# A change to a kernel

A Trainium2 kernel in raw Bass. Each change is traced through the code before it is run; then its result is given, and at the end why.

## The inputs

From the reference program:

~~~python
D_MODEL = 1024
BATCH = 1
SEQ = 1024
DEPTH = 1
CTX_LEN = 256
GRID_W = 64
A_HEADS = 4
A_HEAD_DIM = 128
A_WIDTH = A_HEADS * A_HEAD_DIM
A_CHUNK = 64
B_GROUPS = 4
B_GROUP_DIM = 128
B_WIDTH = B_GROUPS * B_GROUP_DIM
C_GROUPS = 4
C_GROUP_DIM = 128
C_WIDTH = C_GROUPS * C_GROUP_DIM
SGU_CHUNK = 128
ROWS_PER_CHUNK = SGU_CHUNK // GRID_W
N_BRANCH = 3
A_IN = 4 * A_WIDTH
IN_COLS = A_IN + A_WIDTH + B_WIDTH + 2 * C_WIDTH + N_BRANCH * D_MODEL
N_EXPERTS = 16
D_EXPERT = 1024
CAPACITY_FACTOR = 2
EPS = 1e-6
LB_FLOOR = 1e-20
kernel_name = 'hybrid_hgrn2_fourier_sgu_ecmoe_diffusion_block'
_drawn_inputs = setup_inputs
def setup_inputs(seed: int = 0) -> dict:
    key = jax.random.key(seed)
    ks = jax.random.split(key, 18)
    nrm = lambda k, shape, s: jax.random.normal(k, shape, jnp.float32) * s
    return {
        'x': nrm(ks[0], (BATCH, SEQ, D_MODEL), 1.0),
        'c': nrm(ks[1], (BATCH, D_MODEL), 1.0),
        'ctx': nrm(ks[2], (BATCH, CTX_LEN, D_MODEL), 1.0),
        'c_ctx': nrm(ks[3], (D_MODEL,), 1.0),
        'ada_w': nrm(ks[4], (DEPTH, D_MODEL, 6 * D_MODEL), 0.5 * D_MODEL ** -0.5),
        'ada_b': nrm(ks[5], (DEPTH, 6 * D_MODEL), 0.02),
        'norm_w': 1.0 + nrm(ks[6], (DEPTH, 4, D_MODEL), 0.05),
        'w_in': nrm(ks[7], (DEPTH, D_MODEL, IN_COLS), D_MODEL ** -0.5),
        'hgrn_lb_raw': nrm(ks[8], (2, DEPTH, A_WIDTH), 0.5),
        'hgrn_gnorm_w': 1.0 + nrm(ks[9], (DEPTH, A_HEAD_DIM), 0.05),
        'sgu_w': nrm(ks[10], (DEPTH, C_GROUPS, SGU_CHUNK, SGU_CHUNK), SGU_CHUNK ** -0.5),
        'sgu_b': 1.0 + nrm(ks[11], (DEPTH, C_GROUPS, SGU_CHUNK), 0.05),
        'sgu_norm_w': 1.0 + nrm(ks[12], (DEPTH, C_GROUPS, C_GROUP_DIM), 0.05),
        'w_branch': nrm(ks[13], (DEPTH, N_BRANCH, A_WIDTH, D_MODEL), A_WIDTH ** -0.5),
        'w_out': nrm(ks[14], (DEPTH, D_MODEL, D_MODEL), D_MODEL ** -0.5),
        'router_w': nrm(ks[15], (DEPTH, D_MODEL, N_EXPERTS), D_MODEL ** -0.5),
        'exp_w13': nrm(ks[16], (DEPTH, N_EXPERTS, D_MODEL, 2 * D_EXPERT), D_MODEL ** -0.5),
        'exp_w2': nrm(ks[17], (DEPTH, N_EXPERTS, D_EXPERT, D_MODEL), D_EXPERT ** -0.5),
    }
def setup_inputs(seed=0):
    import zlib
    import numpy as np
    out = dict(_drawn_inputs(seed))
    spreads = {}
    factors = {'ctx': 64.0, 'c_ctx': 42.942, 'sgu_b': 2.945, 'sgu_norm_w': 2.947, 'hgrn_gnorm_w': 2.765}
    for name, (base, spread) in spreads.items():
        noise = np.random.default_rng([zlib.crc32(name.encode()), seed]).standard_normal(out[name].shape)
        drawn = base * np.exp(spread * noise) if base else spread * noise
        out[name] = __import__('jax').numpy.asarray(drawn.astype(out[name].dtype))
    for name, factor in factors.items():
        out[name] = (out[name] * factor).astype(out[name].dtype)
    return out
~~~

## The kernel

This version passes the check below. Parts that the changes do not touch are left out, as marked.

~~~python
import math
from contextlib import ExitStack
import numpy as np
import concourse.bass as bass
from concourse import mybir
ALU = mybir.AluOpType
ACT = mybir.ActivationFunctionType
AX = mybir.AxisListType
F32 = mybir.dt.float32
F32R = mybir.dt.float32r
U32 = mybir.dt.uint32
U8 = mybir.dt.uint8
P = 128
D = 1024
T = 1024
TC = 256
H = 4
HD = 128
AW = H * HD
NE = 16
CAP = 2 * T // NE
NK = D // P
NT = T // P
NTC = TC // P
HALF = 512
EPS = 1e-6
# ... lines 27 to 38 stand in the diff
    w = 2 * np.pi / T
    parts = [np.cos(w * ((t * even) % T)), np.sin(w * ((t * even[1:-1]) % T)),
             np.cos(w * ((t * odd) % T)), np.sin(w * ((t * odd) % T))]
# ... lines 42 to 52 left out
        self.banks, self.full, self.sems = banks, full, drained
        self.keys, self.count, self.n = {}, {e: 0 for e in drained}, 0
        self.jobs = []
    def plan(self, key, consumer):
        assert key not in self.keys, key
        self.count[consumer] += 1
        self.keys[key] = self.n
        self.jobs.append((consumer, self.count[consumer]))
        self.n += 1
    def bank(self, key):
        return self.banks[self.keys[key] % len(self.banks)]
# ... lines 64 to 68 left out
    def filled(self, key):
        return self.full, self.keys[key] + 1
    def freed(self, key):
        return self.sems[self.jobs[self.keys[key]][0]]
    def drained(self, key):
        consumer, count = self.jobs[self.keys[key]]
        return self.sems[consumer], count
def schedule():
    steps = [("small",)]
# ... lines 78 to 83 left out
    for h in range(H):
# ... lines 85 to 91 left out
        if h + 1 < H:
            steps += [("prepare", h + 1)]
        steps += [("kv", h), ("out", h)]
# ... lines 95 to 124 stand in the diff
        def sem(name):
            return stack.enter_context(nc.semaphore(name))
        space = -(-nc.sbuf_base // 32) * 32
        sb("fence", [P, 49152])
        AT_H, AT_W, AT_V, AT_OA, AT_A, AT_B = 0, 8192, 20480, 28672, 32768, 40960
# ... lines 130 to 142 stand in the diff
        Gt = r_v[:, NT * AW:].rearrange("p (t n) -> p t n", t=NT)
        oaT = r_oa[:].rearrange("p (h t) -> p h t", h=H)
        U = r_b[:, 7168:8192]
        totals = sb("totals", [P, 2 * NT])
        hb = []
        for r in (r_a, r_b):
            hb.append(dict(X1=r[:, 0:2048].rearrange("p (c a t) -> p c a t", c=NT, a=2),
                           X2=r[:, 2048:4096].rearrange("p (c a t) -> p c a t", c=NT, a=2),
                           F=r[:, 4096:6144],
# ... lines 152 to 156 left out
        zb = r_a[:, 0:4096].rearrange("p (t n) -> p t n", t=NT)
        tdft = r_a[:, 4096:8192].rearrange("p (t n) -> p t n", t=4)
        zfold = [r_b[:, 0:2048].rearrange("p (t n) -> p t n", t=4),
                 r_b[:, 2048:4096].rearrange("p (t n) -> p t n", t=4)]
        AB = r_b[:, 4096:8192].rearrange("p (g e n) -> p g e n", g=4, e=2)
        obT = r_a[:, 0:4096].rearrange("p (g t) -> p g t", g=4)
# ... lines 163 to 175 stand in the diff
        cols = sb("cols", [P, 20])
        gate_add = sb("gate_add", [P, 8])
# ... lines 178 to 180 left out
        csilu = sb("csilu", [P, 2, NK])
# ... lines 182 to 186 left out
        gnorm = sb("gnorm", [P, HD])
# ... lines 188 to 194 left out
        o_sb = sb("o_sb", [P, NT, HD])
# ... lines 196 to 198 left out
        wsraw = o_sb[:, 0:4, :]
        wsT = o_sb[:, 4:8, :]
# ... lines 201 to 212 stand in the diff
        aff = r_b[0:NE, 6144:7168]
        aff2 = r_b[0:NE, 7168:8192]
# ... lines 215 to 235 left out
        banks = [stack.enter_context(nc.psum_tensor(f"bank{i}", [P, 512], F32)) for i in range(8)]
        G = Psum(banks[0:4], sem("g_full"), dict(act=sem("g_drained_act"), dve=sem("g_drained_dve")))
        L = Psum(banks[4:6], sem("l_full"), dict(act=sem("l_drained_act"), dve=sem("l_drained_dve")))
        S2 = Psum(banks[6:8], sem("s_full"), dict(act=sem("s_drained_act"), dve=sem("s_drained_dve")))
        block_jobs = {}
        for st in STEPS:
# ... lines 242 to 266 left out
            elif k in ("dft", "dft2"):
                G.plan(st, "act")
# ... lines 269 to 284 stand in the diff
            elif k == "router":
                G.plan(st + (0,), "dve")
# ... lines 287 to 300 stand in the diff
            before[b] = last_in.get(SLOT[b])
            w_count[b] = w_count.get(before[b], 0) + (48 if b[0] == "z" else 16)
# ... lines 303 to 312 stand in the diff
        x_ready = sem("x_ready")
        kc_ready = sem("kc_ready")
        ctx_done = sem("ctx_done")
        s_ready = sem("s_ready")
        o_ms, o_rs, o_gated, o_ready = (sem(n) for n in ("o_ms", "o_rs", "o_gated", "o_ready"))
        fold_done, vv_done = sem("fold_done"), sem("vv_done")
        v_sq, v_ms, v_rs = sem("v_sq"), sem("v_ms"), sem("v_rs")
# ... lines 320 to 325 stand in the diff
        r_sub, r_exp, r_prob, chosen = (sem(n) for n in ("r_sub", "r_exp", "r_prob", "chosen"))
        vstep, pstep, tick = sem("dve_step"), sem("pool_step"), sem("pool_tick")
        added = sem("added")
# ... lines 329 to 338 left out
        def wcol(b):
            def cut(a, c0, n=HALF):
                return a[:, c0:c0 + n].rearrange("(k p) n -> p k n", p=P)
# ... lines 342 to 357 stand in the diff
            sp.dma_start(small[0:8, :], norm_w[0, 0, :].rearrange("(r n) -> r n", r=8)).then_inc(d_small, 16)
            sp.dma_start(small[8:12, :], sgu_b[0]).then_inc(d_small, 16)
            sp.dma_start(small[12:20, :], hgrn_lb_raw.rearrange("a d (h n) -> (a d h) n", h=H)).then_inc(d_small, 16)
# ... lines 361 to 363 left out
            n_block = [0]
            def load_block():
                i = n_block[0]
                b = BLOCKS[i]
# ... lines 368 to 383 stand in the diff
            load_block()
            for t in range(NTC):
# ... lines 386 to 397 left out
            sp.wait_ge(*S2.filled(("ctx_turn", H - 1)))
            sp.wait_ge(*G.filled(("z", H - 1, "fb", 2)))
# ... lines 400 to 428 stand in the diff
                sp.dma_start(xre[t % 2], x[0, t * P:(t + 1) * P, :]).then_inc(d_xre[t % 2], 16)
                if t >= 1:
# ... lines 431 to 434 left out
            def expert_unit(e, u):
                if u < 8:
                    c0 = (u // 2 % 2) * D + (u // 4) * HALF
                    src, k0 = exp_w13[0, e, :, c0:c0 + HALF], u % 2 * 4
                else:
                    c0 = u % 2 * HALF
                    src, k0 = exp_w2[0, e, :, c0:c0 + HALF], (u - 8) // 2 * 4
# ... lines 442 to 462 left out
        def _(pe):
            def claim(stream, key):
                if stream.reuses(key):
                    pe.wait_ge(*stream.last_drained(key))
                return stream.bank(key)
            def weights(b):
                pe.wait_ge(w_full[SLOT[b]], w_count[b])
                return wslot[SLOT[b]]
            def turn(dst, src, n=P):
                return nc.tensor.transpose(dst, src, ident[0:n, 0:n])
            def tokens_by_cols(bank, w, lhs, t, nk=NK):
                for k in range(nk):
                    mm = nc.tensor.matmul(bank[:], lhs[:, k, t * P:(t + 1) * P], w[:, k, :],
                                          start=(k == 0), stop=(k == nk - 1))
                return mm
            pe.wait_ge(ident_ready, 2)
            for st in STEPS:
# ... lines 480 to 627 left out
                elif kind == "mix":
                    _, g, j = st
# ... lines 630 to 640 left out
                elif kind == "oc_turn":
                    _, g, j = st
                    bank = claim(G, st)
                    pe.wait_ge(*G.drained(("mix", 3, 1)))
                    for t in range(4):
# ... lines 646 to 686 stand in the diff
                    for j in range(2):
                        bank = claim(G, st + (j,))
# ... lines 689 to 771 left out
        @block.scalar
        def _(act):
# ... lines 774 to 779 stand in the diff
            for st in STEPS:
                kind = st[0]
# ... lines 782 to 784 left out
                elif kind == "norm_x":
# ... lines 786 to 788 left out
                    for t in range(nt):
                        nc.scalar.activation(o_sb[:].rearrange("p a b -> p (a b)"), xbuf[g][:, t, :], ACT.Square,
                                             scale=1.0 / math.sqrt(D), accum_out=ss[:, 4 * g + t:4 * g + t + 1]).then_inc(x_ss, 1)
# ... lines 792 to 868 left out
                elif kind == "vv_norm":
                    act.wait_ge(*G.drained(("vv", NT - 1)))
                    for j in range(4):
# ... lines 872 to 874 left out
                        nc.scalar.activation(sq, vg[:, 2 * j:2 * j + 2, :], ACT.Square,
                                             scale=1.0 / math.sqrt(P)).then_inc(vv_sq_ready, 1)
                elif kind == "dft":
                    _, g, par = st
                    bank = take(G, st)
                    nc.scalar.copy(AB[:, g, par, :], bank[:]).then_inc(G.freed(st), 1)
                elif kind == "dft2":
                    _, g, par = st
# ... lines 883 to 887 left out
                elif kind == "mix" and st[1:] == (0, 0):
                    act.wait_ge(ws_t, 1)
                    nc.scalar.copy(wsT, banks[4][:].rearrange("p (c t) -> p c t", c=4)).then_inc(ws_t, 1)
                elif kind == "oc_turn":
# ... lines 892 to 924 stand in the diff
                    t = st[1]
                    bank = take(G, st + (1,))
# ... lines 927 to 990 left out
        def _(dve):
            def take(stream, key):
                dve.wait_ge(*stream.filled(key))
                return stream.bank(key)
            n = [0]
            def step(ins):
# ... lines 997 to 1002 stand in the diff
                if kind == "small":
                    step(nc.vector.tensor_copy(cols[:], take(G, st)[:, 0:20]))
# ... lines 1005 to 1013 left out
                elif kind == "ada_cols":
                    nn = st[1]
# ... lines 1016 to 1129 left out
                elif kind == "dft2":
                    _, g, par = st
# ... lines 1132 to 1141 left out
                elif kind == "mix":
                    _, g, j = st
                    bank = take(G, st)
# ... lines 1145 to 1182 stand in the diff
                    nc.vector.tensor_scalar(ss[:, 16 + t:17 + t], ss[:, t:t + 1], EPS, None, ALU.add).then_inc(y_ms, 1)
                    dve.wait_ge(rows_done, 8)
# ... lines 1185 to 1194 left out
                elif kind == "h2_turn":
                    t = st[1]
                    bank = take(G, st + (0,))
# ... lines 1198 to 1204 stand in the diff
                    dve.sem_inc(G.freed(st + (0,)), 1)
                    dve.sem_inc(r_sub, 1)
# ... lines 1207 to 1275 left out
        def _(pool):
# ... lines 1277 to 1285 left out
            for st in STEPS:
# ... lines 1287 to 1299 left out
                elif kind == "prepare":
                    h = st[1]
                    pool.wait_ge(kc_ready, 2 * (h + 1))
                    for l in range(8):
# ... lines 1304 to 1310 left out
                        ins = nc.gpsimd.tensor_tensor(kb[:, :, 1, :], kb[:, :, 1, :], pair[:, 1, :, 0:1].to_broadcast([P, nb, m]), ALU.mult)
                        if l < 7:
                            ins = nc.gpsimd.tensor_tensor(dst[:, :, 0:nb], pair[:, :, :, 0], pair[:, :, :, 1], ALU.mult)
# ... lines 1314 to 1318 left out
                elif kind == "out":
# ... lines 1320 to 1324 left out
                    pool.wait_ge(*S2.drained(("out", h, 1)))
                    nc.gpsimd.tensor_tensor(o_sb[:], o_sb[:], Gt[:, :, h * HD:(h + 1) * HD], ALU.mult).then_inc(o_gated, 1)
# ... lines 1327 to 1342 stand in the diff
                    pool.wait_ge(x1_ms, t + 1)
                    root(rs[:, 8 + t:9 + t], ss[:, 24 + t:25 + t], 1).then_inc(x1_rs, 1)
# ... lines 1345 to 1401 left out
~~~

## The check

Each version is built for the chip and then run in the instruction-level simulator with its race detector on. The run must end, and the outputs must be finite and agree with the reference within bounds. A version can fail by a data race, a semaphore race, a deadlock, NaN or inf, wrong values, a read of memory that it has not written, or a refusal by the build. The simulator fills memory that was never written with NaN and refuses most reads of bytes that still belong to an earlier tile.

## Change 1, to the kernel above

~~~diff
--- before.py
+++ after.py
@@ -27,12 +27,17 @@
 FLOOR = 1e-20
 LEVELS = 7
 COL = dict(q=0, ff=AW, fb=2 * AW, i=3 * AW, ga=4 * AW, zb=5 * AW, u=6 * AW, v=7 * AW, gate=8 * AW)
-SLOTS = 3
+SLOTS = 2
 BLK = NK * HALF
 UNIT = 4 * HALF
 UNITS = 12
 RAW = 6
 PAIRS = 4
+MERGE = [(b, j) for b in (0, 2, 1) for j in range(NK)]
+PART = 4 * P
+MERGE_UNITS = 3 * len(MERGE)
+RING = 4
+ADA_AT = {NK - 1 + i: i for i in range(16)}
 def dft_tables():
     t = np.arange(T // 2)[:, None].astype(np.float64)
     even, odd = np.arange(0, T // 2 + 1, 2), np.arange(1, T // 2, 2)
@@ -95,30 +100,36 @@
     steps += [("fold",)]
     steps += [("u", t) for t in range(NT)] + [("o_turn", H - 1)] + [("vv", t) for t in range(NT)]
     steps += [("vv_norm",)]
-    steps += [("dft", g, par) for g in range(4) for par in range(2)]
-    steps += [("dft2", g, par) for g in range(4) for par in range(2)]
+    for g in range(4):
+        for par in range(2):
+            steps += [("dft", g, par), ("h_split", 2 * g + par)]
+    for g in range(4):
+        steps += [("dft2", g, 0), ("dft2", g, 1), ("o_split", 0, g)]
     steps += [("mix", g, j) for g in range(4) for j in range(2)]
     steps += [("oc_turn", g, j) for g in range(4) for j in range(2)]
-    steps += [("merge", b, n, t) for b in (0, 2, 1) for n in range(2) for t in range(NT)]
-    steps += [("ada_rows", n) for n in range(8)]
-    steps += [("merged_turn", j, k) for j in range(2) for k in range(NK)]
+    for q, (b, j) in enumerate(MERGE):
+        if j == 0 and q:
+            steps += [("o_split", b, g) for g in range(4)]
+        if q == len(MERGE) - 1:
+            steps += [("out_split", 0), ("out_split", 1)]
+        steps += [("merge", q)]
+        if ADA_AT.get(q - 1, 0) % 2:
+            steps += [("ada_rows", ADA_AT[q - 1] // 2)]
+        if q in ADA_AT:
+            steps += [("ada_sum", ADA_AT[q])]
+    steps += [("m_split", 0), ("out_split", 2), ("out_split", 3), ("m_split", 1)]
     for t in range(NT):
-        steps += [("y", t)] + ([("h2_turn", t - 1)] if t else [])
+        steps += [("y", t)] + ([("m_split", t + 2)] if t + 2 < NT else []) + [("y_norm", t)]
+        steps += [("h2_turn", t - 1)] if t else []
     steps += [("h2_turn", NT - 1), ("router",), ("router_turn",), ("choose",), ("choose_turn",)]
     return steps
 def weight_blocks():
     blocks = [("ada_cols", n) for n in range(4)] + [("v",), ("ga",)] + [("z", h) for h in range(H)]
-    blocks += [("zb",), ("u",), ("vv",)]
-    for b in (0, 2, 1):
-        for n in range(2):
-            blocks += [("gate", b, n), ("branch", b, n)]
-    return blocks + [("ada_rows", n) for n in range(8)] + [("out", n) for n in range(2)]
+    return blocks + [("zb",), ("u",), ("vv",)]
 def build(nc, x, c, ctx_in, c_ctx, ada_w, ada_b, norm_w, w_in, hgrn_lb_raw, hgrn_gnorm_w, sgu_w, sgu_b,
           sgu_norm_w, w_branch, w_out, router_w, exp_w13, exp_w2, token_dft, channel_dft, masks_in, out,
           h2_dram, moe_dram):
     STEPS, BLOCKS = schedule(), weight_blocks()
-    merge_steps = [st for st in STEPS if st[0] == "merge"]
-    merge_index = {st: i for i, st in enumerate(merge_steps)}
     with ExitStack() as stack:
         def sb(name, shape, dt=F32):
             return stack.enter_context(nc.sbuf_tensor(name, shape, dt))
@@ -130,13 +141,13 @@
         def place(name, at, n, dt=F32):
             return nc.alloc_sbuf_tensor_at(name, [P, n], dt, offset=space + 4 * at)
         r_h = place("r_h", AT_H, NK * T)
-        r_w = place("r_w", AT_W, SLOTS * BLK)
+        r_w = place("r_w", AT_W, 3 * BLK)
         r_v = place("r_v", AT_V, 2 * NT * AW)
         r_oa = place("r_oa", AT_OA, H * T)
         r_a = place("r_a", AT_A, 8192)
         r_b = place("r_b", AT_B, 8192)
+        r_c = sb("r_c", [P, NK * TC])
         hT = r_h[:].rearrange("p (k t) -> p k t", k=NK)
-        r_c = sb("r_c", [P, NK * TC])
         hcT = r_c[:].rearrange("p (k t) -> p k t", k=NK)
         wslot = [r_w[:, s * BLK:(s + 1) * BLK].rearrange("p (k n) -> p k n", k=NK) for s in range(SLOTS)]
         V = r_v[:, 0:NT * AW].rearrange("p (t n) -> p t n", t=NT)
@@ -163,13 +174,27 @@
         vg = V
         ug = Gt
         ocT = r_a[:, 4096:8192].rearrange("p (g t) -> p g t", g=4)
-        merged = r_b[:].rearrange("p (t n) -> p t n", t=NT)
-        mT = hT
+        mT = r_b[:].rearrange("p (k t) -> p k t", k=NK)
         rows = r_oa[:].rearrange("p (r n) -> p r n", r=4)
         x1 = r_a[:].rearrange("p (t n) -> p t n", t=NT)
-        h2T = r_v[:].rearrange("p (k t) -> p k t", k=NK)
-        ybuf = [r_b[:, 4096 + 1024 * i:5120 + 1024 * i] for i in range(2)]
-        xre = [r_b[:, 6144 + 1024 * i:7168 + 1024 * i] for i in range(2)]
+        h2T = mT
+        ybuf = [r_v[:, 6144 + 1024 * i:7168 + 1024 * i] for i in range(2)]
+        xre = [r_v[:, 4096 + 1024 * i:5120 + 1024 * i] for i in range(2)]
+        h_hi = place("h_hi", AT_W, NK * T, F32R)[:].rearrange("p (k t) -> p k t", k=NK)
+        h_lo = place("h_lo", AT_H, NK * T, F32R)[:].rearrange("p (k t) -> p k t", k=NK)
+        o_hi = place("o_hi", AT_W + 2 * BLK, H * T, F32R)[:].rearrange("p (k t) -> p k t", k=H)
+        o_lo = [place(f"o_lo{b}", at, H * T, F32R)[:].rearrange("p (k t) -> p k t", k=H)
+                for b, at in enumerate((AT_OA, AT_A, AT_A + 4096))]
+        raw_m = [r_v[:, u * PART:(u + 1) * PART].rearrange("p (k n) -> p k n", k=4) for u in range(RING)]
+        wm = place("wm", AT_V + RING * PART, 2 * RING * PART, F32R)
+        wm_hi = [wm[:, 2 * u * PART:(2 * u + 1) * PART].rearrange("p (k n) -> p k n", k=4) for u in range(RING)]
+        wm_lo = [wm[:, (2 * u + 1) * PART:(2 * u + 2) * PART].rearrange("p (k n) -> p k n", k=4) for u in range(RING)]
+        out_raw = [x.rearrange("p (k n) -> p k n", k=4) for x in (
+            r_a[:, 4096:6144], r_a[:, 6144:8192], r_c[:], r_w[:, 2 * BLK:2 * BLK + 2048])]
+        out_hi = place("out_hi", AT_W, 2 * BLK, F32R)[:].rearrange("p (n k c) -> p n k c", n=2, k=NK)
+        out_lo = place("out_lo", AT_H, 2 * BLK, F32R)[:].rearrange("p (n k c) -> p n k c", n=2, k=NK)
+        mt_hi = place("mt_hi", AT_V, 2 * D, F32R)[:].rearrange("p (s k t) -> p s k t", s=2, k=NK)
+        mt_lo = place("mt_lo", AT_V + 2 * D, 2 * D, F32R)[:].rearrange("p (s k t) -> p s k t", s=2, k=NK)
         ident = sb("ident", [P, P])
         half_pow = sb("half_pow", [P, 32])
         small = sb("small", [20, P])
@@ -201,12 +226,13 @@
         pq = [r_c[:, 512 * i:512 * (i + 1)] for i in range(2)]
         snorm = r_c[:, 1024:1536]
         cdft = r_c[:, 1536:1792]
-        sig = [r_v[:, 512 * i:512 * (i + 1)] for i in range(2)]
-        gated = [r_v[:, 1024 + 512 * i:1536 + 512 * i] for i in range(2)]
-        cbig = r_c[:, 0:NK * P].rearrange("p (k m) -> p k m", k=NK)
-        rowb = r_c[:, NK * P:2 * NK * P]
-        roww = r_v[:, 2048:3072]
-        rw = r_c[:, 1024:1152].rearrange("p (k e) -> p k e", e=NE)
+        sig = [r_v[:, 6144 + 512 * i:6656 + 512 * i] for i in range(2)]
+        gated = [r_v[:, 7168 + 512 * i:7680 + 512 * i] for i in range(2)]
+        ada_part = r_c[:].rearrange("p (k n) -> p k n", k=4)
+        flat = o_sb[:].rearrange("p a b -> p (a b)")
+        ada_bias, norm_row = flat[:, 0:HALF], flat[:, HALF:]
+        ones = gnorm
+        rw = gnorm[:].rearrange("p (k e) -> p k e", e=NE)
         prob = r_b[:, 4480:4608].rearrange("p (t e) -> p t e", e=NE)
         pmax = sb("pmax", [P, NT])
         psumm = sb("psumm", [P, NT])
@@ -269,16 +295,13 @@
             elif k in ("mix", "ada_rows"):
                 G.plan(st, "dve")
             elif k == "merge":
-                G.plan(("gate",) + st[1:], "act")
-                G.plan(("branch",) + st[1:], "dve")
-                block_jobs[("gate",) + st[1:3]] = ("gate",) + st[1:]
-                block_jobs[("branch",) + st[1:3]] = ("branch",) + st[1:]
-            elif k == "merged_turn":
-                G.plan(st, "act" if st[2] % 2 else "dve")
+                for j in range(2):
+                    G.plan(("gate",) + st[1:] + (j,), "act")
+                for j in range(2):
+                    G.plan(("branch",) + st[1:] + (j,), "dve")
             elif k == "y":
                 for n in range(2):
                     G.plan(st + (n,), "act")
-                    block_jobs[("out", n)] = st + (n,)
             elif k == "h2_turn":
                 for j in range(2):
                     G.plan(st + (j,), "act" if j else "dve")
@@ -287,14 +310,13 @@
             elif k in ("router_turn", "choose_turn"):
                 for j in range(2):
                     G.plan(st + (j,), "dve")
-            if k in ("ada_cols", "ada_rows"):
+            if k == "ada_cols":
                 block_jobs[st] = st
             elif k in ("v", "ga", "zb", "u", "vv"):
                 block_jobs[(k,)] = st
             elif k == "z":
                 block_jobs[("z", st[1])] = st
-        first3 = BLOCKS.index(("gate", 0, 0))
-        SLOT = {b: i % 2 if i < first3 else (1, 0, 2)[(i - first3) % 3] for i, b in enumerate(BLOCKS)}
+        SLOT = {b: i % SLOTS for i, b in enumerate(BLOCKS)}
         w_full = [sem(f"w_full{s}") for s in range(SLOTS)]
         w_count, last_in, before = {}, {}, {}
         for b in BLOCKS:
@@ -303,10 +325,10 @@
             last_in[SLOT[b]] = b
         d_small, d_mod, d_row, d_late, d_mask, d_tab, d_ws = (sem(n) for n in ("d_small", "d_mod", "d_row", "d_late", "d_mask", "d_tab", "d_ws"))
         d_x = [sem(f"d_x{g}") for g in range(3)]
-        d_rb, d_rw, d_rt, d_xre = sem("d_rb"), sem("d_rw"), sem("d_rt"), [sem("d_xre0"), sem("d_xre1")]
+        d_xre = [sem("d_xre0"), sem("d_xre1")]
         d_h2, d_zero = [sem("d_h2_0"), sem("d_h2_1")], sem("d_zero")
         ident_ready, pow_ready, zero_ready = sem("ident_ready"), sem("pow_ready"), sem("zero_ready")
-        csilu_ready, cbig_ready = sem("csilu_ready"), sem("cbig_ready")
+        csilu_ready = sem("csilu_ready")
         lb_max, lb_ready = sem("lb_max"), sem("lb_ready")
         x_ss, x_ms, x_rs, x_normed = sem("x_ss"), sem("x_ms"), sem("x_rs"), sem("x_normed")
         ga_gated = sem("ga_gated")
@@ -320,6 +342,12 @@
         ws_t, vv_sq_ready, ob_done = sem("ws_t"), sem("vv_sq_ready"), sem("ob_done")
         merged_done = sem("merged_done")
         rows_done = sem("rows_done")
+        h_hi_done, h_lo_done, o_hi_done, o_lo_done = sem("h_hi_done"), sem("h_lo_done"), sem("o_hi_done"), sem("o_lo_done")
+        m_full = [sem(f"m_full{s}") for s in range(RING)]
+        m_hi_done, m_lo_done, m_used = sem("m_hi_done"), sem("m_lo_done"), sem("m_used")
+        d_ada, d_rows, ones_ready, ada_summed, ada_added = (sem(n) for n in ("d_ada", "d_rows", "ones_ready", "ada_summed", "ada_added"))
+        d_out_w = [sem(f"d_out_w{s}") for s in range(4)]
+        out_hi_done, out_lo_done, mt_hi_done, mt_lo_done = (sem(n) for n in ("out_hi_done", "out_lo_done", "mt_hi_done", "mt_lo_done"))
         y_ss, y_ms, y_rs, x1_done, x1_ss, x1_ms, x1_rs, h2_done = (sem(n) for n in (
             "y_ss", "y_ms", "y_rs", "x1_done", "x1_ss", "x1_ms", "x1_rs", "h2_done"))
         yg = sem("yg")
@@ -342,16 +370,19 @@
             k = b[0]
             if k == "ada_cols":
                 return ada_w[0, :, b[1] * HALF:(b[1] + 1) * HALF].rearrange("(p k) n -> p k n", k=NK)
-            if k == "ada_rows":
-                c0 = 2048 + b[1] * HALF
-                return ada_w[0, :, c0:c0 + HALF].rearrange("(p k) n -> p k n", k=NK)
-            if k == "gate":
-                return cut(w_in[0], COL["gate"] + b[1] * D + b[2] * HALF)
-            if k == "branch":
-                return cut(w_branch[0, b[1]], b[2] * HALF)
-            if k == "out":
-                return cut(w_out[0], b[1] * HALF)
             return cut(w_in[0], COL[{"v": "i", "ga": "ga", "zb": "zb", "u": "u", "vv": "v"}[k]])
+        def merge_unit(i):
+            b, j = MERGE[i // 3]
+            if i % 3 < 2:
+                c0, r0 = COL["gate"] + b * D + j * P, i % 3 * HALF
+                src = w_in[0, r0:r0 + HALF, c0:c0 + P]
+            else:
+                src = w_branch[0, b, :, j * P:(j + 1) * P]
+            return src.rearrange("(k p) n -> p k n", p=P)
+        def unit_used(i):
+            if i % 3 == 0:
+                return m_used, i // 3 + 1
+            return G.filled((("gate", "branch")[i % 3 - 1], i // 3, 1))
         block = stack.enter_context(nc.Block())
         @block.sync
         def _(sp):
@@ -368,16 +399,12 @@
                 n_block[0] += 1
                 if before[b]:
                     sp.wait_ge(*G.filled(block_jobs[before[b]]))
-                elif SLOT[b] == 2:
-                    sp.wait_ge(v_sq, 4)
                 w = wslot[SLOT[b]]
                 if b[0] == "z":
                     for j, name in enumerate(("q", "ff", "fb")):
                         c0 = COL[name] + b[1] * HD
                         sp.dma_start(w[:, :, j * HD:(j + 1) * HD],
                                      w_in[0, :, c0:c0 + HD].rearrange("(k p) n -> p k n", p=P)).then_inc(w_full[SLOT[b]], 16)
-                elif b[0] == "branch":
-                    sp.dma_start(w[:, 0:4, :], wcol(b)).then_inc(w_full[SLOT[b]], 16)
                 else:
                     sp.dma_start(w, wcol(b)).then_inc(w_full[SLOT[b]], 16)
             load_block()
@@ -400,29 +427,45 @@
             sp.dma_start(snorm, sgu_norm_w.rearrange("a g n -> a (g n)").to_broadcast([P, 4 * P])).then_inc(d_late, 16)
             sp.dma_start(cdft, channel_dft).then_inc(d_late, 16)
             sp.dma_start(tdft, token_dft.rearrange("(t p) n -> p t n", p=P)).then_inc(d_tab, 16)
-            for _ in range(4):
+            while n_block[0] < len(BLOCKS):
                 load_block()
             sp.wait_ge(o_ready, 4)
             sp.wait_ge(*S2.filled(("o_turn", H - 1, 1)))
             sp.dma_start(wsraw, sgu_w[0].rearrange("g p q -> p g q")).then_inc(d_ws, 16)
-            for n in range(8):
-                while n_block[0] < BLOCKS.index(("ada_rows", n)) + 1:
-                    load_block()
-                seg, j = n // 2, n % 2
-                if j == 0:
-                    if seg == 0:
-                        sp.wait_ge(merged_done, 4 * NT)
-                    else:
-                        sp.wait_ge(rows_done, 2 * seg)
-                    c0 = 2048 + seg * D
-                    sp.dma_start(rowb, ada_b[0:1, c0:c0 + D].to_broadcast([P, D])).then_inc(d_rb, 16)
-                    nw = {0: 1, 1: 1, 2: 2, 3: 3}[seg]
-                    sp.dma_start(roww, norm_w[0, nw:nw + 1, :].to_broadcast([P, D])).then_inc(d_rb, 16)
-            while n_block[0] < len(BLOCKS):
-                load_block()
-            sp.wait_ge(rows_done, 8)
+            sp.wait_ge(*G.filled(("mix", 3, 1)))
+            for i in range(MERGE_UNITS):
+                if i >= RING:
+                    sp.wait_ge(m_lo_done, i - RING + 1)
+                sp.dma_start(raw_m[i % RING], merge_unit(i)).then_inc(m_full[i % RING], 16)
+                if i % 3 or i // 3 - 1 not in ADA_AT:
+                    continue
+                part = ADA_AT[i // 3 - 1]
+                if part:
+                    sp.wait_ge(ada_added, part)
+                else:
+                    sp.wait_ge(ob_done, 8)
+                n, kh = part // 2, part % 2
+                c0 = 2048 + n * HALF
+                src = ada_w[0, :, c0:c0 + HALF].rearrange("(p k) n -> p k n", k=NK)
+                sp.dma_start(ada_part, src[:, 4 * kh:4 * kh + 4, :]).then_inc(d_ada, 16)
+                if kh:
+                    if n:
+                        sp.wait_ge(rows_done, n)
+                    nw, r0 = (1, 1, 2, 3)[n // 2], n % 2 * HALF
+                    sp.dma_start(ada_bias, ada_b[0:1, c0:c0 + HALF].to_broadcast([P, HALF])).then_inc(d_rows, 16)
+                    sp.dma_start(norm_row, norm_w[0, nw:nw + 1, r0:r0 + HALF].to_broadcast([P, HALF])).then_inc(d_rows, 16)
+            for u in range(4):
+                if u == 0:
+                    sp.wait_ge(*G.filled(("branch", 2 * NK - 1, 1)))
+                elif u == 2:
+                    sp.wait_ge(ada_added, 16)
+                elif u == 3:
+                    sp.wait_ge(*G.filled(("branch", len(MERGE) - 1, 1)))
+                n, kh = u // 2, u % 2
+                sp.dma_start(out_raw[u], w_out[0, kh * HALF:(kh + 1) * HALF, n * HALF:(n + 1) * HALF].rearrange(
+                    "(k p) n -> p k n", p=P)).then_inc(d_out_w[u], 16)
+            sp.wait_ge(*G.filled(("ada_rows", 7)))
             sp.dma_start(rw, router_w[0].rearrange("(k p) e -> p k e", p=P)).then_inc(d_row, 16)
-            sp.wait_ge(*G.filled(("merged_turn", 1, NK - 1)))
             for t in range(NT):
                 if t >= 2:
                     sp.wait_ge(x1_done, t - 1)
@@ -646,41 +689,51 @@
                         mm = turn(bank[:, t * P:(t + 1) * P], ug[:, 4 * j + t, g * P:(g + 1) * P])
                     mm.then_inc(G.full, 1)
                 elif kind == "merge":
-                    _, b, n, t = st
-                    w = weights(("gate", b, n))
-                    tokens_by_cols(claim(G, ("gate",) + st[1:]), w, hT, t).then_inc(G.full, 1)
-                    w = weights(("branch", b, n))
-                    bank = claim(G, ("branch",) + st[1:])
-                    if n == 0 and t == 0:
-                        if b == 0:
-                            pe.wait_ge(*S2.drained(("o_turn", H - 1, 1)))
-                        elif b == 2:
-                            pe.wait_ge(*G.drained(("oc_turn", 3, 1)))
-                        else:
-                            pe.wait_ge(ob_done, 8)
-                    tokens_by_cols(bank, w, (oaT, obT, ocT)[b], t, 4).then_inc(G.full, 1)
+                    q = st[1]
+                    b = MERGE[q][0]
+                    for part in range(3):
+                        i = 3 * q + part
+                        if i == 0:
+                            pe.wait_ge(h_lo_done, NK)
+                        if part == 2 and MERGE[q][1] == 0:
+                            pe.wait_ge(o_lo_done, 4 * (q // NK + 1))
+                        pe.wait_ge(m_lo_done, i + 1)
+                        for j in range(2):
+                            key = ("branch" if part == 2 else "gate", q, j)
+                            bank = G.bank(key) if part == 1 else claim(G, key)
+                            xh, xl = (h_hi, h_lo) if part < 2 else (o_hi, o_lo[b])
+                            for k in range(4):
+                                kx = 4 * part + k if part < 2 else k
+                                first, last = part != 1 and k == 0, part and k == 3
+                                cut = slice(j * HALF, (j + 1) * HALF)
+                                wh, wl = wm_hi[i % RING][:, k, :], wm_lo[i % RING][:, k, :]
+                                nc.tensor.matmul(bank[:], wh, xh[:, kx, cut], start=first, stop=False)
+                                nc.tensor.matmul(bank[:], wh, xl[:, kx, cut], start=False, stop=False)
+                                mm = nc.tensor.matmul(bank[:], wl, xh[:, kx, cut], start=False, stop=bool(last))
+                            if part:
+                                mm.then_inc(G.full, 1)
+                            elif j:
+                                mm.then_inc(m_used, 1)
                 elif kind == "ada_rows":
-                    w = weights(st)
+                    n = st[1]
                     bank = claim(G, st)
-                    pe.wait_ge(cbig_ready, 1)
-                    for k in range(NK):
-                        mm = nc.tensor.matmul(bank[:], cbig[:, k, :], w[:, k, :], start=(k == 0), stop=(k == NK - 1))
-                    mm.then_inc(G.full, 1)
-                elif kind == "merged_turn":
-                    _, j, k = st
-                    bank = claim(G, st)
-                    pe.wait_ge(merged_done, 4 * NT)
-                    for t in range(4):
-                        mm = turn(bank[:, t * P:(t + 1) * P], merged[:, 4 * j + t, k * P:(k + 1) * P])
-                    mm.then_inc(G.full, 1)
+                    pe.wait_ge(ones_ready, 1)
+                    pe.wait_ge(ada_summed, n + 1)
+                    nc.tensor.matmul(bank[:], ones[:], rows[:, n // 2, n % 2 * HALF:(n % 2 + 1) * HALF],
+                                     start=True, stop=True).then_inc(G.full, 1)
                 elif kind == "y":
                     t = st[1]
-                    if t == 0:
-                        pe.wait_ge(*G.drained(("merged_turn", 1, NK - 1)))
-                        pe.wait_ge(*G.drained(("merged_turn", 1, NK - 2)))
+                    pe.wait_ge(mt_lo_done, t + 1)
                     for n in range(2):
-                        w = weights(("out", n))
-                        tokens_by_cols(claim(G, st + (n,)), w, mT, t).then_inc(G.full, 1)
+                        bank = claim(G, st + (n,))
+                        if t == 0:
+                            pe.wait_ge(out_lo_done, 2 * n + 2)
+                        for k in range(NK):
+                            hi, lo = mt_hi[:, t % 2, k, :], mt_lo[:, t % 2, k, :]
+                            nc.tensor.matmul(bank[:], hi, out_hi[:, n, k, :], start=(k == 0), stop=False)
+                            nc.tensor.matmul(bank[:], hi, out_lo[:, n, k, :], start=False, stop=False)
+                            mm = nc.tensor.matmul(bank[:], lo, out_hi[:, n, k, :], start=False, stop=(k == NK - 1))
+                        mm.then_inc(G.full, 1)
                 elif kind == "h2_turn":
                     t = st[1]
                     pe.wait_ge(h2_done, t + 1)
@@ -774,6 +827,12 @@
             def take(stream, key):
                 act.wait_ge(*stream.filled(key))
                 return stream.bank(key)
+            def split_unit(i):
+                if i < MERGE_UNITS:
+                    act.wait_ge(m_full[i % RING], 16 * (i // RING + 1))
+                    if i >= RING:
+                        act.wait_ge(*unit_used(i - RING))
+                    nc.scalar.copy(wm_hi[i % RING], raw_m[i % RING]).then_inc(m_hi_done, 1)
             act.wait_ge(d_mod, 48)
             for j in range(2):
                 nc.scalar.activation(csilu[:, j, :], craw[:, j, :], ACT.Silu).then_inc(csilu_ready, 1)
@@ -892,33 +951,67 @@
                     _, g, j = st
                     bank = take(G, st)
                     nc.scalar.copy(ocT[:, g, j * HALF:(j + 1) * HALF], bank[:]).then_inc(G.freed(st), 1)
+                elif kind == "h_split":
+                    k = st[1]
+                    if k == 0:
+                        act.wait_ge(*G.filled(("vv", NT - 1)))
+                    nc.scalar.copy(h_hi[:, k, :], hT[:, k, :]).then_inc(h_hi_done, 1)
+                elif kind == "o_split":
+                    _, b, g = st
+                    if b == 0 and g == 0:
+                        act.wait_ge(v_sq, 4)
+                        act.wait_ge(*S2.drained(("o_turn", H - 1, 1)))
+                    elif g == 0:
+                        act.wait_ge(*G.filled(("branch", (NK if b == 2 else 2 * NK) - 1, 1)))
+                        if b == 1:
+                            act.wait_ge(ob_done, 8)
+                        else:
+                            act.wait_ge(*G.drained(("oc_turn", 3, 1)))
+                    nc.scalar.copy(o_hi[:, g, :], (oaT, obT, ocT)[b][:, g, :]).then_inc(o_hi_done, 1)
                 elif kind == "merge":
-                    key = ("gate",) + st[1:]
-                    i = merge_index[st]
-                    bank = take(G, key)
-                    if i >= 2:
-                        act.wait_ge(*G.drained(("branch",) + merge_steps[i - 2][1:]))
-                    nc.scalar.activation(sig[i % 2], bank[:], ACT.Sigmoid).then_inc(G.freed(key), 1)
-                elif kind == "merged_turn" and st[2] % 2:
-                    _, j, k = st
-                    bank = take(G, st)
-                    nc.scalar.copy(mT[:, k, j * HALF:(j + 1) * HALF], bank[:]).then_inc(G.freed(st), 1)
-                elif kind == "y":
+                    q = st[1]
+                    if q == 0:
+                        act.wait_ge(*G.filled(("oc_turn", 3, 1)))
+                        for i in range(4):
+                            split_unit(i)
+                    split_unit(3 * q + 4)
+                    for j in range(2):
+                        key = ("gate", q, j)
+                        bank = take(G, key)
+                        if q:
+                            act.wait_ge(*G.drained(("branch", q - 1, j)))
+                        nc.scalar.activation(sig[j], bank[:], ACT.Sigmoid).then_inc(G.freed(key), 1)
+                    split_unit(3 * q + 5)
+                    split_unit(3 * q + 6)
+                elif kind == "out_split":
+                    u = st[1]
+                    act.wait_ge(d_out_w[u], 16)
+                    if u == 0:
+                        act.wait_ge(*G.filled(("gate", len(MERGE) - 1, 1)))
+                    nc.scalar.copy(out_hi[:, u // 2, u % 2 * 4:u % 2 * 4 + 4, :], out_raw[u]).then_inc(out_hi_done, 1)
+                elif kind == "m_split":
+                    t = st[1]
+                    if t == 0:
+                        act.wait_ge(merged_done, 4 * NK)
+                        act.wait_ge(*G.filled(("branch", len(MERGE) - 1, 1)))
+                    elif t >= 2:
+                        act.wait_ge(*G.filled(("y", t - 2, 1)))
+                    nc.scalar.copy(mt_hi[:, t % 2], mT[:, :, t * P:(t + 1) * P]).then_inc(mt_hi_done, 1)
+                elif kind == "y_norm":
                     t = st[1]
                     for n in range(2):
-                        bank = take(G, st + (n,))
-                        if t == 0 and n == 0:
-                            act.wait_ge(*G.filled(("merged_turn", 1, NK - 1)))
+                        key = ("y", t, n)
+                        bank = take(G, key)
                         if t >= 2 and n == 0:
                             act.wait_ge(d_h2[t % 2], 16 * (t // 2))
                             act.wait_ge(*G.filled(("h2_turn", t - 2, 1)))
-                        nc.scalar.copy(ybuf[t % 2][:, n * HALF:(n + 1) * HALF], bank[:]).then_inc(G.freed(st + (n,)), 1)
-                    act.wait_ge(*G.drained(st + (1,)))
-                    nc.scalar.activation(o_sb[:].rearrange("p a b -> p (a b)"), ybuf[t % 2], ACT.Square, scale=1.0 / math.sqrt(D),
+                        nc.scalar.copy(ybuf[t % 2][:, n * HALF:(n + 1) * HALF], bank[:]).then_inc(G.freed(key), 1)
+                    act.wait_ge(*G.drained(("y", t, 1)))
+                    nc.scalar.activation(flat, ybuf[t % 2], ACT.Square, scale=1.0 / math.sqrt(D),
                                          accum_out=ss[:, t:t + 1]).then_inc(y_ss, 1)
                     act.wait_ge(x1_done, t + 1)
                     act.wait_ge(y_ss, t + 1)
-                    nc.scalar.activation(o_sb[:].rearrange("p a b -> p (a b)"), x1[:, t, :], ACT.Square, scale=1.0 / math.sqrt(D),
+                    nc.scalar.activation(flat, x1[:, t, :], ACT.Square, scale=1.0 / math.sqrt(D),
                                          accum_out=ss[:, 8 + t:9 + t]).then_inc(x1_ss, 1)
                     act.wait_ge(x1_ss, t + 1)
                 elif kind == "h2_turn":
@@ -997,6 +1090,11 @@
                 ins.then_inc(vstep, 1)
                 n[0] += 1
                 dve.wait_ge(vstep, n[0])
+            def split_unit(i):
+                if i < MERGE_UNITS:
+                    dve.wait_ge(m_hi_done, i + 1)
+                    nc.vector.tensor_tensor(wm_lo[i % RING], raw_m[i % RING], wm_hi[i % RING].bitcast(F32),
+                                            ALU.subtract).then_inc(m_lo_done, 1)
             nc.vector.memset(zero, 0.0).then_inc(zero_ready, 1)
             for st in STEPS:
                 kind = st[0]
@@ -1145,38 +1243,72 @@
                     uu = ug[:, 4 * j:4 * j + 4, g * P:(g + 1) * P]
                     nc.vector.scalar_tensor_tensor(uu, bank[:].rearrange("p (t n) -> p t n", t=4), cols[:, 8 + g:9 + g], uu,
                                                    ALU.add, ALU.mult).then_inc(G.freed(st), 1)
+                elif kind == "h_split":
+                    k = st[1]
+                    dve.wait_ge(h_hi_done, k + 1)
+                    nc.vector.tensor_tensor(h_lo[:, k, :], hT[:, k, :], h_hi[:, k, :].bitcast(F32), ALU.subtract).then_inc(h_lo_done, 1)
+                elif kind == "o_split":
+                    _, b, g = st
+                    dve.wait_ge(o_hi_done, 4 * (0, 2, 1)[b] + g + 1)
+                    nc.vector.tensor_tensor(o_lo[b][:, g, :], (oaT, obT, ocT)[b][:, g, :], o_hi[:, g, :].bitcast(F32),
+                                            ALU.subtract).then_inc(o_lo_done, 1)
                 elif kind == "merge":
-                    _, b, nn, t = st
-                    i = merge_index[st]
-                    key = ("branch",) + st[1:]
-                    bank = take(G, key)
-                    dve.wait_ge(*G.drained(("gate",) + st[1:]))
-                    if b == 0:
-                        nc.vector.tensor_tensor(merged[:, t, nn * HALF:(nn + 1) * HALF], bank[:], sig[i % 2], ALU.mult).then_inc(G.freed(key), 1)
-                    else:
-                        if i - 2 >= 2 * NT:
-                            dve.wait_ge(merged_done, i - 1 - 2 * NT)
-                        nc.vector.tensor_tensor(gated[i % 2], bank[:], sig[i % 2], ALU.mult).then_inc(G.freed(key), 1)
+                    q = st[1]
+                    b, jj = MERGE[q]
+                    if q == 0:
+                        for i in range(4):
+                            split_unit(i)
+                    split_unit(3 * q + 4)
+                    split_unit(3 * q + 5)
+                    for j in range(2):
+                        key = ("branch", q, j)
+                        bank = take(G, key)
+                        dve.wait_ge(*G.drained(("gate", q, j)))
+                        if b == 0:
+                            nc.vector.tensor_tensor(mT[:, jj, j * HALF:(j + 1) * HALF], bank[:], sig[j], ALU.mult).then_inc(G.freed(key), 1)
+                        else:
+                            if q > NK:
+                                dve.wait_ge(merged_done, 2 * (q - NK) - 1 + j)
+                            nc.vector.tensor_tensor(gated[j], bank[:], sig[j], ALU.mult).then_inc(G.freed(key), 1)
+                    split_unit(3 * q + 6)
+                elif kind == "ada_sum":
+                    part = st[1]
+                    dve.wait_ge(d_ada, 16 * (part + 1))
+                    acc = rows[:, part // 4, part // 2 % 2 * HALF:(part // 2 % 2 + 1) * HALF]
+                    for k in range(4):
+                        cs = csilu[:, 0, 4 * (part % 2) + k:4 * (part % 2) + k + 1]
+                        if k == 0 and part % 2 == 0:
+                            step(nc.vector.tensor_scalar(acc, ada_part[:, 0, :], cs, None, ALU.mult))
+                        else:
+                            step(nc.vector.scalar_tensor_tensor(acc, ada_part[:, k, :], cs, acc, ALU.mult, ALU.add))
+                    dve.sem_inc(ada_added, 1)
+                    if part % 2:
+                        dve.sem_inc(ada_summed, 1)
                 elif kind == "ada_rows":
                     nn = st[1]
                     seg, j = nn // 2, nn % 2
                     bank = take(G, st)
-                    dve.wait_ge(d_rb, 32 * (seg + 1))
+                    dve.wait_ge(d_rows, 32 * (nn + 1))
                     dst = rows[:, seg, j * HALF:(j + 1) * HALF]
-                    step(nc.vector.tensor_tensor(dst, bank[:], rowb[:, j * HALF:(j + 1) * HALF], ALU.add))
+                    step(nc.vector.tensor_tensor(dst, bank[:], ada_bias, ALU.add))
                     dve.sem_inc(G.freed(st), 1)
-                    w = roww[:, j * HALF:(j + 1) * HALF]
                     if seg == 1:
                         dve.sem_inc(rows_done, 1)
                     elif seg == 2:
-                        nc.vector.scalar_tensor_tensor(dst, dst, 1.0, w, ALU.add, ALU.mult).then_inc(rows_done, 1)
+                        nc.vector.scalar_tensor_tensor(dst, dst, 1.0, norm_row, ALU.add, ALU.mult).then_inc(rows_done, 1)
                     else:
-                        nc.vector.tensor_tensor(dst, dst, w, ALU.mult).then_inc(rows_done, 1)
-                elif kind == "merged_turn" and st[2] % 2 == 0:
-                    _, j, k = st
-                    bank = take(G, st)
-                    nc.vector.tensor_copy(mT[:, k, j * HALF:(j + 1) * HALF], bank[:]).then_inc(G.freed(st), 1)
-                elif kind == "y":
+                        nc.vector.tensor_tensor(dst, dst, norm_row, ALU.mult).then_inc(rows_done, 1)
+                elif kind == "out_split":
+                    u = st[1]
+                    dve.wait_ge(out_hi_done, u + 1)
+                    cut = (slice(None), u // 2, slice(u % 2 * 4, u % 2 * 4 + 4))
+                    nc.vector.tensor_tensor(out_lo[cut], out_raw[u], out_hi[cut].bitcast(F32), ALU.subtract).then_inc(out_lo_done, 1)
+                elif kind == "m_split":
+                    t = st[1]
+                    dve.wait_ge(mt_hi_done, t + 1)
+                    nc.vector.tensor_tensor(mt_lo[:, t % 2], mT[:, :, t * P:(t + 1) * P], mt_hi[:, t % 2].bitcast(F32),
+                                            ALU.subtract).then_inc(mt_lo_done, 1)
+                elif kind == "y_norm":
                     t = st[1]
                     y = ybuf[t % 2]
                     dve.wait_ge(y_ss, t + 1)
@@ -1198,7 +1330,6 @@
                     nc.vector.tensor_copy(h2T[:, 0:4, t * P:(t + 1) * P], bank[:].rearrange("p (k t) -> p k t", k=4)).then_inc(G.freed(st + (0,)), 1)
                 elif kind == "router":
                     bank = take(G, st + (0,))
-                    dve.wait_ge(d_h2[0], 8 * NT)
                     logits = bank[:, 0:NT * NE].rearrange("p (t e) -> p t e", e=NE)
                     step(nc.vector.tensor_reduce(pmax[:], logits, AX.X, ALU.max))
                     step(nc.vector.tensor_tensor(prob, logits, pmax[:].rearrange("p (t o) -> p t o", o=1).to_broadcast([P, NT, NE]), ALU.subtract))
@@ -1327,16 +1458,15 @@
                 elif kind == "vv_norm":
                     pool.wait_ge(v_ms, 1)
                     root(rs[:, 0:32], ss[:, 0:32], 32).then_inc(v_rs, 1)
-                elif kind == "merge" and st[1] != 0:
-                    _, b, nn, t = st
-                    i = merge_index[st]
-                    pool.wait_ge(*G.drained(("branch",) + st[1:]))
-                    mm = merged[:, t, nn * HALF:(nn + 1) * HALF]
-                    nc.gpsimd.tensor_tensor(mm, mm, gated[i % 2], ALU.add).then_inc(merged_done, 1)
-                elif kind == "ada_rows" and st[1] == 0:
-                    pool.wait_ge(ob_done, 8)
-                    nc.gpsimd.tensor_copy(cbig, csilu[:, 0, :].rearrange("p (k o) -> p k o", o=1).to_broadcast([P, NK, P])).then_inc(cbig_ready, 1)
-                elif kind == "y":
+                elif kind == "merge" and st[1] >= NK:
+                    q = st[1]
+                    for j in range(2):
+                        pool.wait_ge(*G.drained(("branch", q, j)))
+                        mm = mT[:, MERGE[q][1], j * HALF:(j + 1) * HALF]
+                        nc.gpsimd.tensor_tensor(mm, mm, gated[j], ALU.add).then_inc(merged_done, 1)
+                elif kind == "mix" and st[1:] == (0, 0):
+                    nc.gpsimd.memset(ones[:], 1.0).then_inc(ones_ready, 1)
+                elif kind == "y_norm":
                     t = st[1]
                     pool.wait_ge(y_ms, t + 1)
                     root(rs[:, t:t + 1], ss[:, 16 + t:17 + t], 1).then_inc(y_rs, 1)
~~~

### Trace

**Step 1. The diff, hunk by hunk.**
- Constants: `SLOTS` 3→2, plus `MERGE` (24 pairs), `PART`=512, `MERGE_UNITS`=72, `RING`=4, `ADA_AT` {7:0 … 22:15}.
- Schedule: split steps, `merge` by q, `ada_sum`, `y_norm`. Blocks end at `vv` (13).
- Memory: `mT` and `h2T` in `r_b`; `ybuf`, `xre`, `sig`, `gated` in `r_v`; F32R overlays on `r_h`, `r_w`, `r_v`, `r_oa`, `r_a`; `ada_part` on `r_c`; bias rows on `o_sb`; `ones` and `rw` on `gnorm`.
- Psum plans: two gate and two branch banks per q.
- New semaphores for splits, ring and ada.
- SP: ring loads, ada parts, `out_raw`, `rw`.
- PE, ACT, DVE, Pool: handlers rewritten; the DVE `d_h2` wait at `router` is removed.

**Step 2. Overlays.** `h_hi` is 8192 floats at `AT_W`, exactly slots 0 and 1. `o_hi` starts at 8192 in `r_w` and has 4096, ending at 12288. `wm` covers `r_v` 2048:6144, `sig` 6144:7168, `gated` 7168:8192. `mt_hi` is `r_v` 0:2048, `mt_lo` 2048:4096, `xre` 4096:6144, `ybuf` 6144:8192. All fit, and the space does not grow.

**Step 3. h split.** Is a slot or `hT` still read by PE? ACT does `act.wait_ge(*G.filled(("vv", NT - 1)))` before `h_hi`. Matmuls complete in order, as the Trainium skill's TensorE page says, so all earlier reads are over. DVE's in-place `h_lo` waits for `h_hi_done` k+1, after ACT's read of the same slice. PE waits `h_lo_done, NK`.

**Step 4. o split.** b=0 waits `v_sq` 4 and the `o_turn` drain. b=2 waits branch 7 filled and oc_turn drained; b=1 waits branch 15 filled and `ob_done`. The DVE index `(0, 2, 1)[b]` gives counts 1..4, 5..8, 9..12 in step order. PE asks for 4, 8, 12 at q=0, 8, 16. The counts agree.

**Step 5. Ring entry.** `raw_m` (`r_v` 0:2048, old `vg`) is loaded after mix (3,1) filled. `wm` and `sig` also touch `ug`; ACT waits oc_turn (3,1) filled before `split_unit(0)`. Both regions are dead by then.

**Step 6. Ring reuse.** SP reloads raw slot i%4 after `m_lo_done` i-3, i.e. unit i-4 subtracted; ACT's copy precedes it. ACT overwrites `wm_hi` after `unit_used(i-4)`. Unit 4 uses unit 0: `m_used` ≥1, incremented on PE's j=1 last part-0 matmul. Unit 5: gate (0,1) filled. Unit 6: branch (0,1) filled. Each marks the last read of its unit. `m_full` 16*(i//4+1) cannot be met early, since one load per slot is in flight.

**Step 7. Can the ring deadlock?** q=0: units 0..3 are split, then ACT 4 waits only PE part 0. The gates need units 0, 1. ACT 5 waits gate filled; DVE 5 precedes its branch take, while the branch needs only unit 2. ACT 6 waits branch (0,1), DVE 6 follows. Middle q=9: units 27..30 are already split, 31 first, then the same order. Last q=23: the q=22 step did 70 and 71. So `out_split` 0, placed before merge 23 and waiting gate (23,1), is satisfiable: PE needs 69, 70 and banks drained by steps before it.

**Step 8. PSUM.** Plan order gate0, gate1, branch0, branch1 matches PE's increments. Part 1 reuses `G.bank(key)` with no `start`. The two open gate groups sit in different banks, so neither `first_mm` clears the other's bits, the hazard of the skill's PSUM page. With `ada_rows` inserted, branch1 of the next q takes its bank, which DVE drains in the earlier step.

**Step 9. Values.** Output partitions are feature columns j*128.., free is tokens, so it lands in `mT[:, jj, ...]` untransposed. Gate rows r0 = part*512 match kx = 4*part+k. `wh·xh + wh·xl + wl·xh` leaves only the tiny lo·lo term.

**Step 10. Pool accumulation.** `merged_done` gets 2 per q from 8: total 32 = `4 * NK`. DVE at q=9 waits 1 then 2; at q=23, j=1 waits 30, which is q=22's second add. The `gated` reuse is covered. Both operands are in SBUF, legal for Pool.

**Step 11. ada parts.** Part p is loaded at unit 3(p+8) after `ada_added` ≥ p; DVE adds p-1 at q=p+6, which needs units up to 3(p+8), issued before that wait. Part 15 also wants `rows_done` 7: ada_rows 6 is at q=21, before units 70 and 71 are needed. No cycle. Part 0 waits `ob_done` 8; `snorm` was read before mix. `rows` overlays `o_lo[0]`, and DVE has taken branch (7,1) by ada_sum 0. The `(p k)` rows match `csilu` columns 4*kh+k, and the ones matmul sums the partitions. `d_rows` 32*(nn+1) has one pair in flight, guarded by `rows_done`. DVE's dependent adds go through `step`, as the skill's VectorE page demands for a same-engine read after write.

**Step 12. gnorm.** Pool's `memset(ones)` at mix (0,0) has no wait of its own. It follows Pool's `v_ms` wait, past the hgrn steps of DVE. The exact `gnorm` reader is left out. `rw` is loaded after ada_rows 7 filled, the last `ones` read.

**Step 13. out weights.** `out_raw[0]` and `[1]` (`r_a` upper, `o_lo[2]`) load after branch 15; `[2]` on `r_c` after `ada_added` 16; `[3]` over `o_hi` after branch 23. `out_hi` and `out_lo` replace `h_hi` and `h_lo` after gate (23,1). x1 tiles 4..7 come after both engines' out_split. PE n=0 wants `out_lo_done` 2, n=1 wants 4; both counts match.

**Step 14. y loop.** m_split 0 waits `merged_done` 32 and branch 23: ring, `sig` and `gated` are dead. m_split 2 waits y (0,1) filled before slot 0 is rewritten. `xre` loads follow SP's branch 23 wait. h2_turn t writes columns t of `h2T`, the same bytes as `mT` tile t; y(t) required `mt_lo_done` t+1, so both reads are over. The o_sb scratch follows ada_rows 7 through `mt_lo_done`.

**Step 15. Removed wait.** `dve.wait_ge(d_h2[0], 8 * NT)` guarded `prob` at `r_b` 4480 against the `ybuf` store. `ybuf` is now in `r_v`, so `prob` meets only `h2T`, whose last reader is the router matmul that DVE takes. Whether an expert buffer in `r_v` is written before the last `ybuf` store has landed depends on lines left out.

**Step 16. Operands.** F32R tiles are all written with F32R output dtype and subtracted through `.bitcast(F32)`. Shapes agree: [P,4,128], [P,8,128], [P,4,512]. SBUF offsets are element-aligned.

**Step 17. Weighing.** No printed line yields a fault. The riskiest new access is `h2T` over `mT`, closed by `pe.wait_ge(mt_lo_done, t + 1)`. The residual doubt is the unseen expert-phase reuse of `r_v` and the unseen `gnorm` reader, either of which would be a data race. The forecast is a pass.

Verdict before the run: it passes the check (chance of passing: 77 in 100).

### Result

The version passed the check.

## Why change 1 passed

A near version deadlocked:

~~~text
DeadlockException: Deadlock detected!
simulate(): machine quiescent with 54 timeline(s) still parked — deadlock:
  core 0 I-196: parked on SemWait { wait: SyncWait { sync_type: semaphore, id: 170, ant_name: Some("ada_added"), wait_mode: sem_ge_imm, wait_value: Some(1), wait_reg: None }, receive_overhead_ns: 0 }
  core 0 I-3245: parked on SemWait { wait: SyncWait { sync_type: semaphore, id: 101, ant_name: Some("g_drained_act"), wait_mode: sem_ge_imm, wait_value: Some(127), wait_reg: None }, receive_overhead_ns: 29 }
~~~

From that version to this one:

~~~diff
--- before.py
+++ after.py
@@ -38,5 +38,5 @@
 MERGE_UNITS = 3 * len(MERGE)
 RING = 4
-ADA_AT = {8: (0, 1), **{9 + i: (2 + i,) for i in range(14)}}
+ADA_AT = {NK - 1 + i: i for i in range(16)}
 def dft_tables():
     t = np.arange(T // 2)[:, None].astype(np.float64)
@@ -114,7 +114,8 @@
             steps += [("out_split", 0), ("out_split", 1)]
         steps += [("merge", q)]
-        if q - 1 in ADA_AT and ADA_AT[q - 1][-1] % 2:
-            steps += [("ada_rows", ADA_AT[q - 1][-1] // 2)]
-        steps += [("ada_sum", i) for i in ADA_AT.get(q, ())]
+        if ADA_AT.get(q - 1, 0) % 2:
+            steps += [("ada_rows", ADA_AT[q - 1] // 2)]
+        if q in ADA_AT:
+            steps += [("ada_sum", ADA_AT[q])]
     steps += [("m_split", 0), ("out_split", 2), ("out_split", 3), ("m_split", 1)]
     for t in range(NT):
@@ -437,20 +438,21 @@
                     sp.wait_ge(m_lo_done, i - RING + 1)
                 sp.dma_start(raw_m[i % RING], merge_unit(i)).then_inc(m_full[i % RING], 16)
-                if i % 3 == 0:
-                    for part in ADA_AT.get(i // 3 - 1, ()):
-                        if part:
-                            sp.wait_ge(ada_added, part)
-                        else:
-                            sp.wait_ge(ob_done, 8)
-                        n, kh = part // 2, part % 2
-                        c0 = 2048 + n * HALF
-                        src = ada_w[0, :, c0:c0 + HALF].rearrange("(p k) n -> p k n", k=NK)
-                        sp.dma_start(ada_part, src[:, 4 * kh:4 * kh + 4, :]).then_inc(d_ada, 16)
-                        if kh:
-                            if n:
-                                sp.wait_ge(rows_done, n)
-                            nw, r0 = (1, 1, 2, 3)[n // 2], n % 2 * HALF
-                            sp.dma_start(ada_bias, ada_b[0:1, c0:c0 + HALF].to_broadcast([P, HALF])).then_inc(d_rows, 16)
-                            sp.dma_start(norm_row, norm_w[0, nw:nw + 1, r0:r0 + HALF].to_broadcast([P, HALF])).then_inc(d_rows, 16)
+                if i % 3 or i // 3 - 1 not in ADA_AT:
+                    continue
+                part = ADA_AT[i // 3 - 1]
+                if part:
+                    sp.wait_ge(ada_added, part)
+                else:
+                    sp.wait_ge(ob_done, 8)
+                n, kh = part // 2, part % 2
+                c0 = 2048 + n * HALF
+                src = ada_w[0, :, c0:c0 + HALF].rearrange("(p k) n -> p k n", k=NK)
+                sp.dma_start(ada_part, src[:, 4 * kh:4 * kh + 4, :]).then_inc(d_ada, 16)
+                if kh:
+                    if n:
+                        sp.wait_ge(rows_done, n)
+                    nw, r0 = (1, 1, 2, 3)[n // 2], n % 2 * HALF
+                    sp.dma_start(ada_bias, ada_b[0:1, c0:c0 + HALF].to_broadcast([P, HALF])).then_inc(d_rows, 16)
+                    sp.dma_start(norm_row, norm_w[0, nw:nw + 1, r0:r0 + HALF].to_broadcast([P, HALF])).then_inc(d_rows, 16)
             for u in range(4):
                 if u == 0:
~~~

The tightest place is SP's ring, because SP also waits inside it for the ada accumulation. At unit `3(p+8)` it issues `sp.dma_start(raw_m[i % RING], merge_unit(i))`, then waits `sp.wait_ge(ada_added, part)`. Part p-1 is added by DVE after merge q = p+6, whose last split is `split_unit(3 * q + 6)`, unit 3p+24, exactly the unit just issued. `ADA_AT = {NK - 1 + i: i for i in range(16)}`, one part per merge, keeps that equality.

The near version had `8: (0, 1)`. At unit 27 SP loads part 0 and then, for part 1, waits for `ada_added` 1 before issuing unit 28. DVE reaches `ada_sum` 0 only after merge 8, which starts with `split_unit(28)`. That needs `m_hi_done` 29 from ACT, and ACT needs unit 28's load. The message shows the park on `ada_added` with `wait_value: Some(1)`. The other printed park, `g_drained_act` 127, is likely downstream; its engine is not named. The rule comes from the code: a wait on an in-order queue must not need work that lies behind it on that queue.

The trace in hindsight. The forecast was right. Step 11 decided it: "DVE adds p-1 at q=p+6, which needs units up to 3(p+8), issued before that wait" recounts exactly, as does `rows_done` 7 from ada_rows 6 at q=21. Step 12 (the `gnorm` reader) and step 15 (expert buffers in `r_v`) rested on left-out lines; the pass settles both for the simulator's check, not for a chip.

To carry over. When a DMA queue that feeds a ring also waits for a consumer's progress on another stream, compute the highest ring unit that consumer needs before it signals, and check that this unit is issued ahead of the wait, above all where one ring position carries two such loads.
